# A change to a kernel

A Trainium2 kernel in raw Bass for eight cores. Each change is traced through the code before it is run; then its result is given, and at the end why.

## The inputs

From the reference program:

~~~python
D_MODEL = 1024
BATCH = 4
SEQ = 8192
DEPTH = 1
N_MEM = 256
HEAD_DIM = 64
N_ATTN_HEADS = 8
N_MEM_HEADS = 4
POOL_WINDOWS = (2, 4, 8, 16)
N_POOL_GROUPS = 4
POOL_GROUP_DIM = 64
D_ATTN = N_ATTN_HEADS * HEAD_DIM
D_POOL = N_POOL_GROUPS * POOL_GROUP_DIM
D_XMEM = N_MEM_HEADS * HEAD_DIM
D_MIX = D_ATTN + D_POOL + D_XMEM
D_IN = 3 * D_ATTN + D_POOL + D_XMEM
DILATED = ((128, 1), (512, 4), (2048, 16))
BLK = 128
D_FF = 4 * D_MODEL
EPS = 1e-6
kernel_name = 'hymba_dilated_pool_memory_layer'
def setup_inputs(seed: int = 0) -> dict:
    key = jax.random.key(seed)
    ks = jax.random.split(key, 13)
    def nrm(k, shape, fan_in):
        return jax.random.normal(k, shape, jnp.float32) * (fan_in ** -0.5)
    def gain(k, shape):
        return 1.0 + 0.1 * jax.random.normal(k, shape, jnp.float32)
    return {
        'x': jax.random.normal(ks[0], (BATCH, SEQ, D_MODEL), jnp.float32),
        'mem': jax.random.normal(ks[1], (BATCH, N_MEM, D_MODEL), jnp.float32),
        'g_mix': gain(ks[2], (DEPTH, D_MODEL)),
        'w_in': nrm(ks[3], (DEPTH, D_MODEL, D_IN), D_MODEL),
        'g_mem': gain(ks[4], (DEPTH, D_MODEL)),
        'w_mem_kv': nrm(ks[5], (DEPTH, D_MODEL, 2 * D_XMEM), D_MODEL),
        'w_pool': nrm(ks[6], (DEPTH, N_POOL_GROUPS, POOL_GROUP_DIM, POOL_GROUP_DIM), POOL_GROUP_DIM),
        'pool_scale': gain(ks[7], (DEPTH, D_POOL)),
        'w_out': nrm(ks[8], (DEPTH, D_MIX, D_MODEL), D_MIX),
        'g_ffn': gain(ks[9], (DEPTH, D_MODEL)),
        'w_ff1': nrm(ks[10], (DEPTH, D_MODEL, D_FF), D_MODEL),
        'w_ff2': nrm(ks[11], (DEPTH, D_FF, D_MODEL), D_FF),
        'g_final': gain(ks[12], (D_MODEL,)),
    }
~~~

## The kernel

This version passes the check below. Parts that the changes do not touch are left out, as marked.

~~~python
import math
import numpy as np
from contextlib import ExitStack
import concourse.bass as bass
import concourse.mybir as mybir
from concourse.bass_utils import run_bass_kernel_spmd
F32 = mybir.dt.float32
BF16 = mybir.dt.bfloat16
AF = mybir.ActivationFunctionType
ALU = mybir.AluOpType
D = 1024
SEQ = 8192
NB = 4
TOK = 512
NHALO = 4
NOWN = 8
NT = NHALO + NOWN
LAST = NT - 1
EPS = 1e-6
NRING = 3
KSLOTS = 2
NPB = 4
NBATCH = 24
P_V, P_K, P_Q, P_UM = 0, 1, 2, 3
P_WOUT = 4
P_FF1 = 6
P_FF2 = 14
P_KVM = 22
NPIECES = 23
G_MIX, G_FFN, G_FIN, G_MEM = 0, 1, 2, 3
SLOT = {P_V: 0, P_UM: 1, P_K: 2}
PROJ = {"v": P_V, "k": P_K, "q": P_Q, "u": P_UM}
KORD = (6, 7, 4, 5, 0, 1, 2, 3)
PARTS = ((0, 256), (256, 384), (384, 512))
NRAW = 8
class Signal:
    def __init__(self, sem, known):
        self.sem, self.known = sem, known
        self.value, self.after, self.passed = 0, {}, {}
    def up(self, event, by=1):
        self.value += by
        self.after[event] = self.value
        return self.sem, by
    def wait_ge(self, engine, event):
        value = self.known[event] if self.known else 1
        if self.passed.get(str(engine.engine), 0) < value:
            self.passed[str(engine.engine)] = value
            engine.wait_ge(self.sem, value)
    def wait_last(self, engine):
        engine.wait_ge(self.sem, max(self.known.values()) if self.known else 1)
def xbuf(j):
    return (1, 0, 2, 1, 0, 1)[j] if j <= NHALO + 1 else (j + 1) % 2
def merged(groups, side):
    side = sorted(side, key=lambda t: t[0])
    out, p = [], 0
    for s, g in enumerate(groups):
        while p < len(side) and side[p][0] <= s:
            out += side[p][1]
            p += 1
        out += g
    for _, g in side[p:]:
        out += g
    return out
# ... lines 64 to 83 left out
PIECES = ring_pieces()
POOL_STEPS = {True: 14, False: 10}
def pos_square(kind, j, at, pitch):
    return [(at + pitch * k, [("sq", kind, j, k)]) for k in range(8)]
def pos_norm(kind, j, at, pitch):
    return [(at + pitch * k, [("norm", kind, j, k)]) for k in range(8)]
def ends_pair(i):
    return i in (1, 3) or (i >= 4 and (i - 4) % 5 == 4)
def out_chunk(i):
    return 6 + i // 2 if i < 4 else (i - 4) // 5
def pos_attention(j, pitch, at=0):
    out = []
    for i in range(0, NBATCH, 2):
        p0 = at + pitch * i
        out.append((p0, [("front", j, i), ("front", j, i + 1)]))
        out.append((p0 + 2, [("back", j, i, "pool")]))
        out.append((p0 + (4 if ends_pair(i) else 3), [("back", j, i + 1, "pool")]))
        out += [(p0 + 4, [("shiftk", j, out_chunk(b))]) for b in (i, i + 1) if ends_pair(b) and i >= 4 and j < LAST]
    return out
def issues(order):
    out, n = [], 3
    for step in order:
# ... lines 106 to 116 left out
def halo_order():
# ... lines 118 to 123 left out
    for q in range(4):
        o += [("castw", P_K, q, "act"), ("ksweep", 0, q)]
    o += [("castw", P_V, 0, "act"), ("castw", P_V, 1, "dve"), ("castw", P_V, 2, "act"), ("stat", "mix", 0),
          ("castw", P_V, 3, "dve"), ("column", 0)]
    o += [("kout", 0, ol) for ol in range(4)] + [("vsweep", 0, q) for q in range(4)] + [("vrest", 0)]
    o += [("chunk", 1, k) for k in range(8)] + [("xload", "sp", 4, "h")]
    o += [("vout", 0, b) for b in (3, 0, 1, 2)] + [("hput", 0)] + [("ksweep", 1, q) for q in range(4)]
    o += [("stat", "mix", 1), ("column", 1)] + [("kout", 1, ol) for ol in range(4)]
    o += [("chunk", 2, k) for k in range(8)] + [("vsweep", 1, q) for q in range(4)] + [("vrest", 1)]
    o += [("chunk", 3, k) for k in range(2)] + [("vout", 1, b) for b in (3, 0, 1, 2)] + [("hput", 1)]
    o += [("ksweep", 2, q) for q in range(3)] + [("stat", "mix", 2), ("column", 2), ("loadum",), ("ksweep", 2, 3)]
    o += [("chunk", 3, k) for k in range(2, 8)] + [("kout", 2, ol) for ol in range(4)]
    o += [("vsweep", 2, q) for q in range(4)] + [("stat", "mix", 3)] + [("norm", "mix", 3, k) for k in range(8)]
    o += [("vrest", 2), ("loadmem",)]
    o += [("vout", 2, b) for b in (3, 0, 1, 2)] + [("hput", 2)] + [("ksweep", 3, q) for q in range(4)]
    o += [("sq", "mix", 4, k) for k in range(4)] + [("kout", 3, 0), ("kout", 3, 1)]
    o += [("sq", "mix", 4, k) for k in range(4, 8)] + [("kout", 3, 2), ("kout", 3, 3)]
    o += [("vsweep", 3, q) for q in range(4)] + [("stat", "mix", 4), ("margin",)]
    o += [("norm", "mix", 4, k) for k in range(8)] + [("vrest", 3), ("xload", "sp", 5, "h")]
    o += [("vout", 3, b) for b in range(4)] + [("vread", 3), ("hget",)]
    return o
def first_projections():
    j = NHALO
    groups = [[("usweep", q)] for q in range(4)] + [[("proj", j, "v", b, 2)] for b in range(4)]
    groups[-1] = groups[-1] + [("vread", j)]
    groups += [[("proj", j, n, ol, 2)] for n in "kq" for ol in range(4)] + [[("mem", n)] for n in range(4)]
    side = [(8, [("writeback",)])]
    side += pos_square("mem", 0, 0, 0.3) + [(5, [("stat", "mem", 0)])] + pos_norm("mem", 0, 5.2, 0.3)
    side += pos_square("mix", j + 1, 7, 0.5) + [(15, [("stat", "mix", j + 1)])] + pos_norm("mix", j + 1, 15.3, 0.5)
    side += [(5.5 + 0.6 * n, [("pool", j, n)]) for n in range(POOL_STEPS[True] + 1)] + [(16.5, [("maps", j)])]
    return merged(groups, side) + [("xload", "pool", j, "r"), ("xload", "pool", j + 2, "h")]
# ... lines 155 to 158 left out
    for name, ol in (("k", 0), ("k", 1), ("q", 0), ("k", 2), ("q", 1), ("k", 3)):
        left += [(0, ("proj", j, name, ol, 0)), (9 + 5 * ol, ("proj", j, name, ol, 1))]
    o, used, fronts, kept = [], 0, 0, None
    def fill(n):
        while n and left and fronts >= left[0][0]:
            step = left.pop(0)[1]
            if step[2] == "k" and step[4] == 1:
                o.append(("shiftk", NHALO, step[3]))
            o.append(step)
            n -= 1
# ... lines 169 to 194 left out
    first, last = j == NHALO, j == LAST
# ... lines 196 to 219 left out
    def release():
        now = list(held)
        held.clear()
        held.extend(("rawsq",) + g[1:] for g in now if g[0] == "scale")
        return now
# ... lines 225 to 239 left out
    first, last = j == NHALO, j == LAST
# ... lines 241 to 272 left out
def full_order():
    o = halo_order() + first_projections() + first_attention()
    for j in range(NHALO, NT):
        o += mix_order(j) + ffn_order(j)
    return issues(o)
def mm_banks(order):
    out, n = {}, 0
    for step in order:
# ... lines 281 to 284 left out
        elif name in ("mem", "wout", "ff1", "ff2part"):
# ... lines 286 to 297 left out
def score_banks(order):
    out, n = {}, 0
    for step in order:
        if step[0] in ("front", "maps") or step[:2] == ("stat", "ffn") and step[2] > NHALO:
            out[step] = n % 2
            n += 1
    return out
# ... lines 305 to 309 left out
    for step in order:
# ... lines 311 to 322 left out
def piece_end(step):
    name = step[0]
    if name == "wout" and step[2] % 4 == 3 or name == "ff1" and step[2] % 4 == 3:
        return step
    if name == "ff2" and step[3] % 2 == 1 and step[4] == 1:
        return step[:4]
    if name == "proj" and step[4] and step[3] == 3:
        return step[:4]
    return None
def emit(nc, known):
    order = full_order()
    MM, SC, SQB = mm_banks(order), score_banks(order), square_buffers(order)
    PIECE = {}
    for n, (pi, j, _, _) in enumerate(PIECES[3:], 3):
        PIECE[pi, j] = n
    def din(name, shape, dtype=F32):
        return nc.dram_tensor(name, shape, dtype, kind="ExternalInput").ap()
    xh = din("xh", [NHALO + NOWN, 128, 8, TOK])
    xr = din("xr", [NOWN, 128, 8, TOK])
# ... lines 342 to 347 left out
    cwpool = din("cwpool", [128, 2, 128])
    csm = din("csm", [128, 8])
    cpc = din("cpc", [128, 2, 16])
    outd = nc.dram_tensor("out", [NOWN, 128, 8, TOK], F32, kind="ExternalOutput").ap()
    sc = nc.dram_tensor("wscratch", [NPIECES, 128, 4096], BF16).ap()
    vs = nc.dram_tensor("vscratch", [3, TOK, 768], BF16).ap()
    vsh = nc.dram_tensor("hscratch", [NHALO - 1, TOK, 768], BF16).ap()
    signals = {}
    with ExitStack() as es:
        def sb(name, shape, dtype):
            return es.enter_context(nc.sbuf_tensor(name, shape, dtype))
        def psum(name, shape, dtype):
            return es.enter_context(nc.psum_tensor(name, shape, dtype))
        def signal(name):
            signals[name] = Signal(es.enter_context(nc.semaphore(name)), known.get(name))
            return signals[name]
        ring = [sb(f"ring{i}", [128, 4096], BF16) for i in range(NRING)]
        KT = sb("KT", [128, 4, KSLOTS * TOK], BF16)
        Vd1 = sb("Vd1", [128, 5, 4 * 192], BF16)
        Vd4 = sb("Vd4", [128, KSLOTS, 4, 4 * 192], BF16)
        K16 = sb("K16", [128, 4, 16, 3, 32], BF16)
        V16 = sb("V16", [128, 16, 4 * 192], BF16)
        Q = sb("Q", [128, 4, 16, 32], BF16)
        QM = sb("QM", [128, 2, TOK], BF16)
        U = sb("U", [128, 2, 16 + TOK], F32)
# ... lines 373 to 378 left out
        X = [sb(f"X{i}", [128, 8, TOK], F32) for i in range(2)]
# ... lines 380 to 395 left out
        colr = [sb(f"colr{i}", [128, 4], F32) for i in range(2)]
# ... lines 397 to 405 left out
        half = [scb[i // 2][:, i % 2, :] for i in range(4)]
# ... lines 407 to 413 left out
        RAW = ["P0", "P1", "P2", "P3", "rt0", "rt1", "sq0", "sq1"]
# ... lines 415 to 421 left out
        ring_back = [signal(f"ring_back{s}") for s in range(NRING)]
        q_in, q_back, kvm_in, mem_in = signal("q_in"), signal("q_back"), signal("kvm_in"), signal("mem_in")
        const_in, gc_in, csm_in, cpc_in = signal("const_in"), signal("gc_in"), signal("csm_in"), signal("cpc_in")
        col_in = [signal(f"col_in{i}") for i in range(2)]
        v_out = {q: [signal(f"v_out_{q}{b}") for b in range(4)] for q in ("sp", "pool")}
        v_in = {q: [signal(f"v_in_{q}{i}") for i in range(2)] for q in ("sp", "pool")}
        v16_in, hput_in = signal("v16_in"), [signal(f"hput{i}") for i in range(NHALO - 1)]
        stored = [[signal(f"stored{i}_{h}") for h in range(2)] for i in range(2)]
        last_io = [signal(f"last{k}") for k in range(8)]
        keyed, valued_h, summed_pe = signal("halo_keys"), signal("halo_values"), signal("norm_sums")
        margined, used_u = signal("halo_u"), signal("first_u")
        mm_done, scored, weighed, mapped = signal("mm_done"), signal("scored"), signal("weighed"), signal("mapped")
        gained_a, squared, rooted, copied_a = signal("gained_a"), signal("squared"), signal("rooted"), signal("copied_a")
        cast_a, exped, denom, relued = signal("cast_a"), signal("exped"), signal("denom"), signal("relued")
        raw_sq, split_a, y_pooled = signal("raw_sq"), signal("split_a"), signal("y_pooled")
        gained_v, summed, normed, copied_v = signal("gained_v"), signal("summed"), signal("normed"), signal("copied_v")
        cast_v, masked, numer, resid = signal("cast_v"), signal("masked"), signal("numer"), signal("resid")
        relu_sq, scaled, split_v, pooled = signal("relu_sq"), signal("scaled"), signal("split_v"), signal("pooled")
        set_v, v_copied, finished, y_last = signal("set_v"), signal("v_copied"), signal("finished"), signal("y_last")
        filled, y_mixed, shifted = signal("filled"), signal("y_mixed"), signal("shifted")
        pe, act, dve, pool, sp = nc.tensor, nc.scalar, nc.vector, nc.gpsimd, nc.sync
        queue = {"sp": sp, "pool": pool, "act": act}
        back_of = {P_V: (ring_back[0], P_V), P_UM: (ring_back[1], P_UM), P_K: (ring_back[2], P_K), P_Q: (q_back, P_Q)}
        back_of |= {pi: (ring_back[n % NRING], n) for n, (pi, _, _, back) in enumerate(PIECES) if back}
        def h_of(j):
            return h2T if j <= NHALO + 1 and j % 2 == 1 else hT
        def tokens(kind, j):
            return PARTS[j] if kind == "part" else (0, 256) if kind == "mem" else (0, TOK)
        def acc_of(kind, j):
            lo, hi = tokens(kind, j)
            if kind == "mem":
                return val[:, lo:hi]
            return (acc[j % 2] if kind == "mix" and j <= NHALO + 1 else acc[1] if kind in ("fin", "part") else acc[0])[:, lo:hi]
        def x_of(kind, j):
            lo, hi = tokens(kind, j)
            if kind == "mem":
                return memf
            return X[LAST % 2][:, :, lo:hi] if kind == "part" else X[xbuf(j)] if kind == "mix" else X[j % 2]
        def x_landed(engine, j, k):
            if j <= 1:
                xq_in[xbuf(j)][k // 2].wait_ge(engine, ("h", j))
            else:
                x_in["sp" if j <= NHALO + 1 else "pool", xbuf(j), k // 4].wait_ge(engine, ("h", j))
        def h_ready(j, k):
            if j < NHALO - 1:
                (gained_a if k % 2 == 0 else gained_v).wait_ge(pe, ("mix", j, k))
            else:
                normed.wait_ge(pe, ("mix", j, k))
        def landed(n):
            (ring_in if PIECES[n][2] else ring_cast)[n % NRING].wait_ge(pe, n)
        def slot_free(engine, n, ended):
            mm_done.wait_ge(engine, ended)
            old = PIECES[n - NRING][0]
            if n < 2 * NRING or PIECES[n - NRING][3]:
                back_of[old][0].wait_ge(engine, back_of[old][1])
        def has_terms(kind, j):
            return kind == "mix" and j > NHALO + 1 or kind == "ffn" and NHALO < j < LAST
# ... lines 479 to 508 left out
        def tensor_program():
            free = {}
            def take(*banks):
                for bank in banks:
                    for done, event in free.pop(bank, ()):
                        done.wait_ge(pe, event)
            def product(out, lhs, rhs, k, n):
                return pe.matmul(out, lhsT=lhs, rhs=rhs, start=k == 0, stop=k == n - 1)
            def halo_tokens(j, k, b):
                t = h_of(j)[:, k, :]
                return t.rearrange("p (a s) -> p a s", s=4)[:, :, b] if j < NHALO - 1 else t[:, b * 128:(b + 1) * 128]
            def halo_values(j, ks, bs):
                bank = ["ob0", "ob1", "mm1", "mm0"]
                out = [ob[0], ob[1], mm[1], mm[0]]
                w = ring[SLOT[P_V]][:].rearrange("p (k c) -> p k c", k=8)
                for k in ks:
                    (cast_v if k // 2 % 2 else cast_a).wait_ge(pe, (P_V, k // 2))
                    h_ready(j, k)
                    for b in bs:
                        if k == 0:
                            take(bank[b])
                        ins = product(out[b][:], halo_tokens(j, k, b), w[:, k, :], k, 8)
                        if k == 7:
                            ins.then_inc(*valued_h.up((j, b)))
                            free[bank[b]] = [(copied_a, ("v", j, b))]
            def a_ready(j, f):
                if j in (NHALO, LAST) and f < NRAW:
                    raw_sq.wait_ge(pe, (j, f))
                else:
                    relu_sq.wait_ge(pe, (j, f))
            for step in order:
# ... lines 540 to 545 left out
                elif name == "ksweep":
                    _, j, q = step
                    w = ring[SLOT[P_K]][:].rearrange("p (k c) -> p k c", k=8)
                    for k in (2 * q, 2 * q + 1):
                        cast_a.wait_ge(pe, (P_K, k // 2))
                        h_ready(j, k)
                        for ol in range(4):
# ... lines 553 to 651 left out
                elif name == "front":
# ... lines 653 to 658 left out
                    else:
                        pr = (i - 4) // 5
                        (copied_v if j == NHALO + 1 else copied_a).wait_ge(pe, ("k", j, pr))
                        copied_a.wait_ge(pe, ("q", j, pr))
                        if i == 8 and j > NHALO:
                            shifted.wait_ge(pe, (j - 1, 3))
                    for c0, nc_, l, q in bt["qk"]:
                        for hh in range(2):
# ... lines 667 to 675 left out
                elif name == "back":
                    _, j, i, _ = step
                    bt, P = batch(j, i), Pbuf[i % NPB]
                    if i >= 4:
                        filled.wait_ge(pe, "last")
                        n = (i - 4) % 5
                        if n < 2 and j == NHALO + 1:
                            v_copied.wait_ge(pe, 3)
                        elif n < 2:
                            copied_a.wait_ge(pe, ("v", j, 3))
                            if j == NHALO:
                                set_v.wait_ge(pe, ("v", j, 3))
                        elif n == 2:
                            v_in["sp" if j <= NHALO + 1 else "pool"][j % 2].wait_ge(pe, j)
                            if j == NHALO:
                                v_in["sp"][(j - 1) % 2].wait_ge(pe, j - 1)
                        elif n == 4:
                            v16_in.wait_ge(pe, j - 2)
                        masked.wait_ge(pe, (j, i))
                    else:
                        set_v.wait_ge(pe, "vmA")
                        exped.wait_ge(pe, (j, i))
                    n = len(bt["pv"])
                    for hh in range(2):
# ... lines 700 to 795 left out
        def scalar_program():
# ... lines 797 to 802 left out
            def square(kind, j, k):
                buf, (lo, hi) = SQB[kind, j, k], tokens(kind, j)
                for done, event in free.get(buf, ()):
                    done.wait_ge(act, event)
                act.activation(out=wide[buf][:, 0:hi - lo], in_=x_of(kind, j)[:, k, :], func=AF.Square).then_inc(
                    *squared.up((kind, j, k)))
                if (kind, j, k) != ("part", len(PARTS) - 1, 7):
                    free[buf] = [(summed, (kind, j, max(k, 1)))]
            for step in order:
# ... lines 812 to 835 left out
                elif name == "split" and step[3] % 2 == 0:
# ... lines 837 to 840 left out
                    else:
                        split_v.wait_ge(act, (kind, j, 1))
                    act.copy(out=thirds[n // 2], in_=acc_of(kind, j)).then_inc(*split_a.up((kind, j, n)))
                elif name == "stat":
                    _, kind, j = step
# ... lines 846 to 858 left out
                    act.activation(out=a, in_=a, func=AF.Exp, scale=-0.5).then_inc(*rooted.up((kind, j)))
                elif name == "column":
                    j = step[1]
                    rooted.wait_ge(act, ("mix", j))
                    if j == 2:
                        copied_a.wait_ge(act, ("v", 0, 2))
                    act.dma_start(out=colr[j % 2][:], in_=acc_of("mix", j)[0:1, :].rearrange("o (a s) -> o a s", s=4)
                                  ).then_inc(*col_in[j % 2].up(j, 16))
                elif name == "castw" and step[3] == "act":
                    _, pi, h, _ = step
                    staged_in[pi][h].wait_ge(act, pi)
                    act.copy(out=ring[SLOT[pi]][:, 1024 * h:1024 * h + 1024], in_=staged[pi][h]).then_inc(
                        *cast_a.up((pi, h)))
                elif name == "kout" and step[1] == NHALO - 1:
                    _, j, ol = step
                    keyed.wait_ge(act, (j, ol))
                    act.copy(out=KT[:, ol, j % KSLOTS * TOK:(j % KSLOTS + 1) * TOK], in_=half[ol]).then_inc(*copied_a.up(("k", j, ol)))
                elif name == "vout":
                    _, j, b = step
                    bank = (ob[0], ob[1], mm[1], mm[0])[b][:].rearrange("p (c s d) -> p c s d", c=4, s=2)
                    valued_h.wait_ge(act, (j, b))
                    if j < NHALO - 1:
                        col_in[j % 2].wait_ge(act, j)
                        if j == 2:
                            hput_in[0].wait_ge(act, 0)
                        act.activation(out=Vd4[:, j % 2, b, :].rearrange("p (c s d) -> p c s d", c=4, s=3)[:, :, 0::2, :],
                                       in_=bank, func=AF.Copy, scale=colr[j % 2][:, b:b + 1]).then_inc(
                            *copied_a.up(("v", j, b)))
                    else:
                        act.copy(out=Vd1[:, (4 * j + b) % 5, :].rearrange("p (c s d) -> p c s d", c=4, s=3)[:, :, 0::2, :],
                                 in_=bank).then_inc(*copied_a.up(("v", j, b)))
                elif name == "usweep" and step[1] == 3:
                    for ol in range(4):
# ... lines 892 to 895 left out
                        else:
                            ins = act.copy(out=QM[:, ol - 2, :].rearrange("p (r c) -> p r c", r=16),
                                           in_=half[ol].rearrange("p (c r) -> p r c", r=16))
                        ins.then_inc(*copied_a.up(("u", NHALO, ol)))
                elif name == "proj" and step[4]:
                    _, j, what, i, _ = step
                    bank = mm[MM[step[:4]]]
                    if what == "v" and j != NHALO + 1:
# ... lines 904 to 908 left out
                        act.copy(out=Vd1[:, (4 * j + i) % 5, :].rearrange("p (c s d) -> p c s d", c=4, s=3)[:, :, 0::2, :],
                                 in_=bank[:].rearrange("p (c s d) -> p c s d", c=4, s=2)).then_inc(*copied_a.up((what, j, i)))
                    elif what == "k" and j != NHALO + 1:
                        mm_done.wait_ge(act, step[:4])
# ... lines 913 to 1001 left out
        def vector_program():
# ... lines 1003 to 1022 left out
            for step in order:
                name = step[0]
                if name == "chunk":
                    _, j, k = step
                    if j < NHALO - 1 and k % 2 == 1:
# ... lines 1028 to 1031 left out
                        dve.tensor_scalar(out=h_of(j)[:, k, :], in0=X[xbuf(j)][:, k, :], scalar1=gc[:, G_MIX, k:k + 1],
                                          scalar2=None, op0=ALU.mult).then_inc(*gained_v.up(("mix", j, k)))
                    add_square("mix", j, k)
                elif name == "sq":
# ... lines 1036 to 1045 left out
                    dve.tensor_copy(out=ring[SLOT[pi]][:, 1024 * h:1024 * h + 1024], in_=staged[pi][h]).then_inc(
                        *cast_v.up((pi, h)))
                elif name == "kout" and step[1] < NHALO - 1:
                    _, j, ol = step
                    keyed.wait_ge(dve, (j, ol))
                    rooted.wait_ge(dve, ("mix", j))
                    dve.tensor_tensor(out=K16[:, ol, :, j, :], in0=acc_of("mix", j).rearrange("p (i r) -> p r i", r=16),
                                      in1=half[ol].rearrange("p (i r) -> p r i", r=16), op=ALU.mult).then_inc(
                        *copied_v.up(("k", j, ol)))
                elif name == "margin":
                    set_v.wait_ge(dve, "U")
                    margined.wait_ge(dve, 1)
                    for ol in range(2):
                        dve.tensor_copy(out=U[:, ol, 0:16], in_=half[1][:, 16 * ol:16 * ol + 16]).then_inc(
                            *copied_v.up(("margin", ol)))
                elif name == "norm":
# ... lines 1062 to 1069 left out
                    dve.scalar_tensor_tensor(out=out, in0=x, scalar=gc[:, g, k:k + 1], in1=acc_of(kind, j), op0=ALU.mult,
                                             op1=ALU.mult).then_inc(*normed.up((kind, j, k)))
                elif name == "proj" and step[4]:
                    _, j, what, i, _ = step
                    bank = mm[MM[step[:4]]]
                    if what == "v" and j == NHALO:
                        copied_a.wait_ge(dve, (what, j, i))
                        dve.memset(Vd1[:, (4 * j + i) % 5, :].rearrange("p (c s d) -> p c s d", c=4, s=3)[:, :, 1, :],
                                   1.0).then_inc(*set_v.up((what, j, i)))
# ... lines 1079 to 1101 left out
                elif name == "front" and step[2] >= 4:
# ... lines 1103 to 1105 left out
                    P = Pbuf[i % NPB][0:bt["keys"]].rearrange("p h (a q) -> p h a q", a=a)
# ... lines 1107 to 1170 left out
        def pool_step(j, n):
            W = 16 + TOK
# ... lines 1173 to 1214 left out
        def load_x(q, j, kind, h):
# ... lines 1216 to 1230 left out
            source = xh[j] if kind == "h" else xr[j - NHALO]
            queue[q].dma_start(out=X[i][:, 4 * h:4 * h + 4, :], in_=source[:, 4 * h:4 * h + 4, :]).then_inc(
                *x_in[q, i, h].up((kind, j), 16))
        def put_v(q, j, b):
            e = queue[q]
            if j >= NHALO + 2:
                v16_in.wait_ge(e, j - 3)
            if j in (NHALO, NHALO + 1):
                set_v.wait_ge(e, ("v", j, b))
            else:
                copied_a.wait_ge(e, ("v", j, b))
            source = vt[:, b, :] if j == NHALO + 1 else Vd1[:, (4 * j + b) % 5, :]
            e.dma_start(out=vs[j % 3][b * 128:(b + 1) * 128, :], in_=source).then_inc(*v_out[q][b].up(j, 16))
        def get_v(q, j):
            e = queue[q]
            for b in range(4):
                v_out[q][b].wait_ge(e, j)
            if j > NHALO:
                weighed.wait_ge(e, (j - 1, NBATCH - 1, 1))
            else:
                hput_in[j - 2].wait_ge(e, j - 2)
            e.dma_start(out=Vd4[:, j % KSLOTS, :, :].rearrange("p r e -> p (r e)"),
                        in_=vs[j % 3].rearrange("(c r) e -> c (r e)", r=4)).then_inc(*v_in[q][j % 2].up(j, 16))
        def far_values(j):
            source = vs[j % 3] if j >= NHALO - 1 else vsh[j]
            pool.dma_start(out=V16[32 * (j % 3):32 * (j % 3) + 32, :, :].rearrange("p r e -> p (r e)"),
                           in_=source.rearrange("(i r) e -> i (r e)", r=16)).then_inc(*v16_in.up(j, 16))
        def gpsimd_program():
            ended = None
            csm_in.wait_ge(pool, "scales")
            for s in range(2):
                for r in range(4):
                    pool.tensor_copy(out=Vd4[:, s, r, :].rearrange("p (c s d) -> p c s d", c=4, s=3)[:, :, 1, :],
# ... lines 1264 to 1269 left out
            for step in order:
# ... lines 1271 to 1280 left out
                    pool.dma_start(out=aT_lo, in_=wall[P_Q]).then_inc(*q_in.up(P_Q, 16))
                    pool.dma_start(out=aT_hi, in_=wall[P_KVM]).then_inc(*kvm_in.up(P_KVM, 16))
                    pool.dma_start(out=wpool[:], in_=cwpool).then_inc(*const_in.up("pool map", 16))
                    pool.dma_start(out=E1[:], in_=cE1).then_inc(*const_in.up("near masks", 16))
                    pool.dma_start(out=E4[:], in_=cE4).then_inc(*const_in.up("middle masks", 16))
                    pool.dma_start(out=M16[:], in_=cM16).then_inc(*const_in.up("all", 16))
                elif name == "hget":
                    cast_v.wait_ge(pool, (P_V, 3))
                    cast_a.wait_ge(pool, (P_V, 2))
                    for j in range(NHALO - 1):
                        hput_in[j].wait_ge(pool, j)
                        far_values(j)
                elif name == "shiftk":
                    _, j, pr = step
                    scored.wait_ge(pool, (j, 4 + 5 * pr + 4))
                    pool.tensor_copy(out=K16[:, pr, :, (j - 1) % 3, :],
                                     in_=KT[:, pr, (j - 1) % 2 * TOK:((j - 1) % 2 + 1) * TOK].rearrange("p (i r) -> p r i", r=16)
                                     ).then_inc(*shifted.up((j, pr)))
                elif name == "shift":
                    j = step[1]
# ... lines 1301 to 1307 left out
                elif name == "back" and ends_pair(step[2]) and step[3] == "pool":
# ... lines 1309 to 1315 left out
                    numer.wait_ge(pool, (j, i, 1))
                    pool.tensor_tensor(out=yT[:, ch, :], in0=val[:], in1=den[:], op=ALU.mult).then_inc(*y_mixed.up((j, ch)))
                elif name == "issue" and not PIECES[step[1]][2]:
                    n = step[1]
# ... lines 1320 to 1330 left out
        def sync_program():
            ended = None
            for h in range(4):
                sp.dma_start(out=X[xbuf(0)][:, 2 * h:2 * h + 2, :], in_=xh[0][:, 2 * h:2 * h + 2, :]).then_inc(
                    *xq_in[xbuf(0)][h].up(("h", 0), 16))
            for pi in (P_K, P_V):
# ... lines 1337 to 1339 left out
            for h in range(4):
                sp.dma_start(out=X[xbuf(1)][:, 2 * h:2 * h + 2, :], in_=xh[1][:, 2 * h:2 * h + 2, :]).then_inc(
                    *xq_in[xbuf(1)][h].up(("h", 1), 16))
            for h in range(2):
                sp.dma_start(out=X[xbuf(2)][:, 4 * h:4 * h + 4, :], in_=xh[2][:, 4 * h:4 * h + 4, :]).then_inc(
                    *x_in["sp", xbuf(2), h].up(("h", 2), 16))
            sp.dma_start(out=cpc_t[:], in_=cpc).then_inc(*cpc_in.up("counts", 16))
            for step in order:
# ... lines 1348 to 1353 left out
                        load_x("sp", step[2], step[3], h)
                elif name == "vout" and step[1] == NHALO - 1:
                    filled.wait_ge(sp, "last")
                    put_v("sp", NHALO - 1, step[2])
                elif name == "proj" and step[4] and step[2] == "v" and step[1] <= NHALO + 1:
                    put_v("sp", step[1], step[3])
                elif name == "hput":
                    j = step[1]
                    copied_a.wait_ge(sp, ("v", j, 2))
                    filled.wait_ge(sp, "last")
                    sp.dma_start(out=vsh[j].rearrange("(c r) e -> c (r e)", r=4),
                                 in_=Vd4[:, j % 2, :, :].rearrange("p r e -> p (r e)")).then_inc(*hput_in[j].up(j, 16))
                elif name == "vread" and step[1] <= NHALO + 1:
                    get_v("sp", step[1])
                elif name == "writeback":
                    mm_done.wait_ge(sp, ("proj", NHALO, "v", 3))
                    for pi in (P_V, P_K, P_UM):
                        s = SLOT[pi]
# ... lines 1372 to 1403 left out
def build_nc():
    known = emit(bass.Bass("TRN2", target_bir_lowering=False), {})
    nc = bass.Bass("TRN2", target_bir_lowering=False)
    assert emit(nc, known) == known
    return nc
# ... lines 1409 to 1429 left out
    E1 = E1.reshape(128, 8, 2, 8, 16).transpose(0, 1, 2, 4, 3).reshape(128, 8, 2, 128)
    E4 = E4[:, :, ::-1].reshape(128, 8, 2, 32, 4).transpose(0, 1, 2, 4, 3).reshape(128, 8, 2, 128)
    return [np.ascontiguousarray(t.astype(np.float32)) for t in (E1, E4, M16)]
def _feature_major(t, perm):
    n = t.shape[0] // TOK
    t = t.reshape(n, TOK, 8, 128)
    if perm:
        t = t.reshape(n, TOK // 16, 16, 8, 128).transpose(0, 2, 1, 3, 4).reshape(n, TOK, 8, 128)
    return np.ascontiguousarray(t.transpose(0, 3, 2, 1))
def _unpack(o):
    n = o.shape[0]
    t = o.transpose(0, 3, 2, 1).reshape(n, 16, TOK // 16, D).transpose(0, 2, 1, 3)
    return np.ascontiguousarray(t).reshape(n * TOK, D)
def _prepare_inputs(x, mem, g_mix, w_in, g_mem, w_mem_kv, w_pool, pool_scale, w_out, g_ffn, w_ff1, w_ff2, g_final):
    f = lambda a: np.ascontiguousarray(np.asarray(a, dtype=np.float32))
# ... lines 1445 to 1448 left out
    def piece_k(w):
        return w.reshape(8, 128, 512).transpose(1, 0, 2).reshape(128, 4096)
# ... lines 1451 to 1470 left out
    for core in range(8):
        b, half = core // 2, core % 2
        xh = np.zeros(((NHALO + NOWN) * TOK, D), np.float32)
# ... lines 1474 to 1483 left out
                w = wins[2 * ch + hf]
                csm[64 * hf:64 * hf + 64, 3 + ch] = 1.0 / w
                if half == 0:
                    t = np.arange(16)
                    cpc[64 * hf:64 * hf + 64, ch, :] = (w / np.minimum(t + 1, w))[None, :]
        m = dict(shared)
        m.update(xh=_feature_major(xh, False), xr=_feature_major(xh[NHALO * TOK:], True),
                 memd=np.ascontiguousarray(mem[b].reshape(256, 8, 128).transpose(2, 1, 0)), csm=csm, cpc=cpc)
        in_maps.append(m)
    return in_maps
_NC_CACHE = {}
def kernel(x, mem, g_mix, w_in, g_mem, w_mem_kv, w_pool, pool_scale, w_out, g_ffn, w_ff1, w_ff2, g_final):
    in_maps = _prepare_inputs(x, mem, g_mix, w_in, g_mem, w_mem_kv, w_pool, pool_scale, w_out, g_ffn, w_ff1, w_ff2,
                              g_final)
    if "nc" not in _NC_CACHE:
        _NC_CACHE["nc"] = build_nc()
    nc = _NC_CACHE["nc"]
    res = run_bass_kernel_spmd(nc, in_maps, core_ids=list(range(8)))
    out = np.zeros((NB, SEQ, D), np.float32)
    for core in range(8):
        b, half = core // 2, core % 2
        out[b, half * (SEQ // 2):(half + 1) * (SEQ // 2)] = _unpack(res.results[core]["out"])
    return out
~~~

## The check

Each version is built for the chip and then run in the instruction-level simulator with its race detector on. The run must end, and the outputs must be finite and agree with the reference within bounds. A version can fail by a data race, a semaphore race, a deadlock, NaN or inf, wrong values, a read of memory that it has not written, or a refusal by the build. The simulator fills memory that was never written with NaN and refuses most reads of bytes that still belong to an earlier tile.

## Change 1, to the kernel above

~~~diff
--- before.py
+++ after.py
@@ -127,20 +127,20 @@
           ("castw", P_V, 3, "dve"), ("column", 0)]
     o += [("kout", 0, ol) for ol in range(4)] + [("vsweep", 0, q) for q in range(4)] + [("vrest", 0)]
     o += [("chunk", 1, k) for k in range(8)] + [("xload", "sp", 4, "h")]
-    o += [("vout", 0, b) for b in (3, 0, 1, 2)] + [("hput", 0)] + [("ksweep", 1, q) for q in range(4)]
+    o += [("vout", 0, b) for b in (3, 0, 1, 2)] + [("spread", 0)] + [("ksweep", 1, q) for q in range(4)]
     o += [("stat", "mix", 1), ("column", 1)] + [("kout", 1, ol) for ol in range(4)]
     o += [("chunk", 2, k) for k in range(8)] + [("vsweep", 1, q) for q in range(4)] + [("vrest", 1)]
-    o += [("chunk", 3, k) for k in range(2)] + [("vout", 1, b) for b in (3, 0, 1, 2)] + [("hput", 1)]
-    o += [("ksweep", 2, q) for q in range(3)] + [("stat", "mix", 2), ("column", 2), ("loadum",), ("ksweep", 2, 3)]
+    o += [("chunk", 3, k) for k in range(2)] + [("vout", 1, b) for b in (3, 0, 1, 2)]
+    o += [("ksweep", 2, q) for q in range(3)] + [("stat", "mix", 2), ("column", 2), ("loadum",), ("spread", 1), ("ksweep", 2, 3)]
     o += [("chunk", 3, k) for k in range(2, 8)] + [("kout", 2, ol) for ol in range(4)]
     o += [("vsweep", 2, q) for q in range(4)] + [("stat", "mix", 3)] + [("norm", "mix", 3, k) for k in range(8)]
     o += [("vrest", 2), ("loadmem",)]
-    o += [("vout", 2, b) for b in (3, 0, 1, 2)] + [("hput", 2)] + [("ksweep", 3, q) for q in range(4)]
+    o += [("vout", 2, b) for b in (3, 0, 1, 2)] + [("spread", 2)] + [("ksweep", 3, q) for q in range(4)]
     o += [("sq", "mix", 4, k) for k in range(4)] + [("kout", 3, 0), ("kout", 3, 1)]
     o += [("sq", "mix", 4, k) for k in range(4, 8)] + [("kout", 3, 2), ("kout", 3, 3)]
     o += [("vsweep", 3, q) for q in range(4)] + [("stat", "mix", 4), ("margin",)]
     o += [("norm", "mix", 4, k) for k in range(8)] + [("vrest", 3), ("xload", "sp", 5, "h")]
-    o += [("vout", 3, b) for b in range(4)] + [("vread", 3), ("hget",)]
+    o += [("vout", 3, b) for b in range(4)] + [("vread", 3)]
     return o
 def first_projections():
     j = NHALO
@@ -351,7 +351,6 @@
     outd = nc.dram_tensor("out", [NOWN, 128, 8, TOK], F32, kind="ExternalOutput").ap()
     sc = nc.dram_tensor("wscratch", [NPIECES, 128, 4096], BF16).ap()
     vs = nc.dram_tensor("vscratch", [3, TOK, 768], BF16).ap()
-    vsh = nc.dram_tensor("hscratch", [NHALO - 1, TOK, 768], BF16).ap()
     signals = {}
     with ExitStack() as es:
         def sb(name, shape, dtype):
@@ -425,7 +424,7 @@
         col_in = [signal(f"col_in{i}") for i in range(2)]
         v_out = {q: [signal(f"v_out_{q}{b}") for b in range(4)] for q in ("sp", "pool")}
         v_in = {q: [signal(f"v_in_{q}{i}") for i in range(2)] for q in ("sp", "pool")}
-        v16_in, hput_in = signal("v16_in"), [signal(f"hput{i}") for i in range(NHALO - 1)]
+        v16_in = signal("v16_in")
         stored = [[signal(f"stored{i}_{h}") for h in range(2)] for i in range(2)]
         last_io = [signal(f"last{k}") for k in range(8)]
         keyed, valued_h, summed_pe = signal("halo_keys"), signal("halo_values"), signal("norm_sums")
@@ -438,7 +437,7 @@
         cast_v, masked, numer, resid = signal("cast_v"), signal("masked"), signal("numer"), signal("resid")
         relu_sq, scaled, split_v, pooled = signal("relu_sq"), signal("scaled"), signal("split_v"), signal("pooled")
         set_v, v_copied, finished, y_last = signal("set_v"), signal("v_copied"), signal("finished"), signal("y_last")
-        filled, y_mixed, shifted = signal("filled"), signal("y_mixed"), signal("shifted")
+        filled, y_mixed, shifted, spread = signal("filled"), signal("y_mixed"), signal("shifted"), signal("spread")
         pe, act, dve, pool, sp = nc.tensor, nc.scalar, nc.vector, nc.gpsimd, nc.sync
         queue = {"sp": sp, "pool": pool, "act": act}
         back_of = {P_V: (ring_back[0], P_V), P_UM: (ring_back[1], P_UM), P_K: (ring_back[2], P_K), P_Q: (q_back, P_Q)}
@@ -515,8 +514,7 @@
             def product(out, lhs, rhs, k, n):
                 return pe.matmul(out, lhsT=lhs, rhs=rhs, start=k == 0, stop=k == n - 1)
             def halo_tokens(j, k, b):
-                t = h_of(j)[:, k, :]
-                return t.rearrange("p (a s) -> p a s", s=4)[:, :, b] if j < NHALO - 1 else t[:, b * 128:(b + 1) * 128]
+                return h_of(j)[:, k, b * 128:(b + 1) * 128]
             def halo_values(j, ks, bs):
                 bank = ["ob0", "ob1", "mm1", "mm0"]
                 out = [ob[0], ob[1], mm[1], mm[0]]
@@ -690,7 +688,10 @@
                             if j == NHALO:
                                 v_in["sp"][(j - 1) % 2].wait_ge(pe, j - 1)
                         elif n == 4:
-                            v16_in.wait_ge(pe, j - 2)
+                            if j == NHALO:
+                                spread.wait_ge(pe, (NHALO - 2, 3))
+                            else:
+                                v16_in.wait_ge(pe, j - 2)
                         masked.wait_ge(pe, (j, i))
                     else:
                         set_v.wait_ge(pe, "vmA")
@@ -862,7 +863,7 @@
                     rooted.wait_ge(act, ("mix", j))
                     if j == 2:
                         copied_a.wait_ge(act, ("v", 0, 2))
-                    act.dma_start(out=colr[j % 2][:], in_=acc_of("mix", j)[0:1, :].rearrange("o (a s) -> o a s", s=4)
+                    act.dma_start(out=colr[j % 2][:], in_=acc_of("mix", j)[0:1, :].rearrange("o (s a) -> o a s", s=4)
                                   ).then_inc(*col_in[j % 2].up(j, 16))
                 elif name == "castw" and step[3] == "act":
                     _, pi, h, _ = step
@@ -880,7 +881,7 @@
                     if j < NHALO - 1:
                         col_in[j % 2].wait_ge(act, j)
                         if j == 2:
-                            hput_in[0].wait_ge(act, 0)
+                            spread.wait_ge(act, (0, 3))
                         act.activation(out=Vd4[:, j % 2, b, :].rearrange("p (c s d) -> p c s d", c=4, s=3)[:, :, 0::2, :],
                                        in_=bank, func=AF.Copy, scale=colr[j % 2][:, b:b + 1]).then_inc(
                             *copied_a.up(("v", j, b)))
@@ -1049,8 +1050,8 @@
                     _, j, ol = step
                     keyed.wait_ge(dve, (j, ol))
                     rooted.wait_ge(dve, ("mix", j))
-                    dve.tensor_tensor(out=K16[:, ol, :, j, :], in0=acc_of("mix", j).rearrange("p (i r) -> p r i", r=16),
-                                      in1=half[ol].rearrange("p (i r) -> p r i", r=16), op=ALU.mult).then_inc(
+                    dve.tensor_tensor(out=K16[:, ol, :, j, :], in0=acc_of("mix", j).rearrange("p (r i) -> p r i", r=16),
+                                      in1=half[ol].rearrange("p (r i) -> p r i", r=16), op=ALU.mult).then_inc(
                         *copied_v.up(("k", j, ol)))
                 elif name == "margin":
                     set_v.wait_ge(dve, "U")
@@ -1248,13 +1249,12 @@
             if j > NHALO:
                 weighed.wait_ge(e, (j - 1, NBATCH - 1, 1))
             else:
-                hput_in[j - 2].wait_ge(e, j - 2)
+                spread.wait_ge(e, (j - 2, 3))
             e.dma_start(out=Vd4[:, j % KSLOTS, :, :].rearrange("p r e -> p (r e)"),
                         in_=vs[j % 3].rearrange("(c r) e -> c (r e)", r=4)).then_inc(*v_in[q][j % 2].up(j, 16))
         def far_values(j):
-            source = vs[j % 3] if j >= NHALO - 1 else vsh[j]
             pool.dma_start(out=V16[32 * (j % 3):32 * (j % 3) + 32, :, :].rearrange("p r e -> p (r e)"),
-                           in_=source.rearrange("(i r) e -> i (r e)", r=16)).then_inc(*v16_in.up(j, 16))
+                           in_=vs[j % 3].rearrange("(i r) e -> i (r e)", r=16)).then_inc(*v16_in.up(j, 16))
         def gpsimd_program():
             ended = None
             csm_in.wait_ge(pool, "scales")
@@ -1284,12 +1284,13 @@
                     pool.dma_start(out=E1[:], in_=cE1).then_inc(*const_in.up("near masks", 16))
                     pool.dma_start(out=E4[:], in_=cE4).then_inc(*const_in.up("middle masks", 16))
                     pool.dma_start(out=M16[:], in_=cM16).then_inc(*const_in.up("all", 16))
-                elif name == "hget":
+                elif name == "spread":
+                    j = step[1]
                     cast_v.wait_ge(pool, (P_V, 3))
-                    cast_a.wait_ge(pool, (P_V, 2))
-                    for j in range(NHALO - 1):
-                        hput_in[j].wait_ge(pool, j)
-                        far_values(j)
+                    copied_a.wait_ge(pool, ("v", j, 2))
+                    for y in range(4):
+                        pool.tensor_copy(out=V16[32 * j:32 * j + 32, y::4, :],
+                                         in_=Vd4[32 * y:32 * y + 32, j % 2, :, :]).then_inc(*spread.up((j, y)))
                 elif name == "shiftk":
                     _, j, pr = step
                     scored.wait_ge(pool, (j, 4 + 5 * pr + 4))
@@ -1357,12 +1358,6 @@
                     put_v("sp", NHALO - 1, step[2])
                 elif name == "proj" and step[4] and step[2] == "v" and step[1] <= NHALO + 1:
                     put_v("sp", step[1], step[3])
-                elif name == "hput":
-                    j = step[1]
-                    copied_a.wait_ge(sp, ("v", j, 2))
-                    filled.wait_ge(sp, "last")
-                    sp.dma_start(out=vsh[j].rearrange("(c r) e -> c (r e)", r=4),
-                                 in_=Vd4[:, j % 2, :, :].rearrange("p r e -> p (r e)")).then_inc(*hput_in[j].up(j, 16))
                 elif name == "vread" and step[1] <= NHALO + 1:
                     get_v("sp", step[1])
                 elif name == "writeback":
@@ -1487,7 +1482,8 @@
                     t = np.arange(16)
                     cpc[64 * hf:64 * hf + 64, ch, :] = (w / np.minimum(t + 1, w))[None, :]
         m = dict(shared)
-        m.update(xh=_feature_major(xh, False), xr=_feature_major(xh[NHALO * TOK:], True),
+        far = (NHALO - 1) * TOK
+        m.update(xh=np.concatenate([_feature_major(xh[:far], True), _feature_major(xh[far:], False)]), xr=_feature_major(xh[NHALO * TOK:], True),
                  memd=np.ascontiguousarray(mem[b].reshape(256, 8, 128).transpose(2, 1, 0)), csm=csm, cpc=cpc)
         in_maps.append(m)
     return in_maps
~~~

### Trace

1. The hunks in order.
   - `halo_order`: `hput` 0, 1 and 2 become `spread`; `spread 1` moves behind `loadum`; `hget` goes.
   - The DRAM tensor `vsh` and the three `hput` semaphores go; one semaphore `spread` arrives.
   - `halo_tokens`: contiguous 128-column slices for every j.
   - PE `back` at n == 4: for j = 4 the wait is `spread` (2,3) in place of `v16_in` 2.
   - `column`: the acc row is read as "(s a)".
   - `vout` at j = 2 waits `spread` (0,3).
   - `kout` for j < 3: "(i r)" becomes "(r i)" on acc and `half`.
   - `get_v` for j = 3 and 4 waits `spread` (1,3) and (2,3).
   - `far_values` reads `vs` only.
   - gpsimd: four `tensor_copy` per j from `Vd4` to `V16`.
   - sync: the `hput` block goes.
   - Host: `xh` blocks 0–2 are packed with perm True.

2. Host order. `_feature_major(..., True)` reshapes 512 tokens to (32, 16) and transposes to (16, 32), so token 16i + r sits at position 32r + i. `far` is 3·512 = 1536 rows, giving 3 blocks; the other 9 stay natural, so the concatenation has 12 = NHALO + NOWN blocks. Block 3, which feeds `Vd1`, `KT` and in all likelihood the margin, keeps its order. `xr` starts at block 4 and is unchanged.

3. Keys. K16[:, ol, :, j, :] has shape [128, 16, 32], indexed (r, i). "p (r i) -> p r i" with r=16 puts position 32r + i at (r, i), which is token 16i + r. The former "(i r)" on natural order named the same token. acc is built column by column from the same permuted x, so its column matches `half`'s. The values are equal.

4. Values in `Vd4`. Slice b takes positions 128b to 128b+127. Partition p = 32y + i is position 32(4b + y) + i, hence r = 4b + y and token 16i + 4b + y. The scale must be acc[128b + p]. "o (s a) -> o a s" with s=4 gives colr[a, s] = acc[128s + a], and `vout` uses `colr[..][:, b:b+1]`. It matches for b = 0 and for b = 3.

5. The copy into `V16`. Required: V16[32j + i, r] = token 16i + r of block j. The copy writes V16[32j:32j+32, y::4, :], that is r = y, y+4, y+8, y+12, from Vd4[32y:32y+32, j%2, 0..3, :]. Index b pairs with r = y + 4b, as step 4 needs. For j=1, y=2, b=3: source partitions 64–95, slot 1; destination partitions 32–63, r = 14. Both sides are [32, 4, 768]. For y=3 the last index is 15, inside 16. j = 0, 1, 2 cover partitions 0–95 and all 16 r.

6. Is the operand legal? Both memories are SBUF, which GpSimd may use; dtypes are bf16 and starts are multiples of 32 partitions. Partition comes from dim 0 and the later steps stay inside the row (3072 elements, then 1), as the Trainium skill's SBUF page asks. Source and destination start at different partitions; the skill states no ban on that.

7. The `column` DMA. The last source dim now steps 128 fp32 elements inside partition 0; the destination is [128, 4]. The skill's DMA page says a strided last dim lowers to one descriptor per element: 512 here, about 32 per engine over 16 engines, far under 65,535. It is slower but legal by that page. The completion count stays 16 on `col_in`.

8. Are the 64-column halves and the ones in `Vd4` written before `spread` reads them? `copied_a.wait_ge(pool, ("v", j, 2))` names the last of the `vout` order (3, 0, 1, 2), and ACT is strict FIFO, so all four blocks are written. The ones come from the Pool fill at the top of `gpsimd_program`. `hput` waited `filled` "last" on sp; `spread` prints no such wait. The skill's GPSIMD page warns that consecutive Pool instructions do not order the Q7 cores across partitions. The fill's operands span all 128 partitions, while a copy of 32 source partitions writes elsewhere, so which core reads a given partition is not stated. Question: is this an unordered read?

9. Testing that. The fills stand at the head of Pool's stream. Before spread 0 reads, Pool must pass a wait on `copied_a` ("v",0,2), which needs weight casts, eight value chunks and a column DMA. The fills are far back by then, though timing is no formal order. Lines 1264–1269 hold the rest of the fills and may hold a wait; they are left out. The printed lines give one engine, its queue order and a long semaphore wait between. This stays a small risk rather than a finding.

10. `V16` as a landing place. `hget` waited `cast_v` (P_V,3) and `cast_a` (P_V,2), which suggests P_V staging shares those bytes. `spread` keeps the first. For the second: PE `halo_values` waits `cast_a` (P_V, k//2) for k = 4, 5 before `valued_h`; ACT waits `valued_h` before `copied_a` ("v", j, 2); Pool waits that. So both ACT casts precede spread 0. Whether some further buffer shares `V16` while blocks 1 and 2 are processed lies in left-out allocation lines.

11. Reuse of `Vd4`. Slot 0: block 0, then block 2. `vout` 2 waits `spread` (0,3), value 4, after Pool's four reads. Slot 1: `get_v("sp", 3)` waits (1,3), value 8. Slot 0 again: `get_v("sp", 4)` waits (2,3), value 12. All increments come from Pool by 1 in program order, so no wait can be met by a different increment.

12. Readers of `V16`. PE at j = 4, n == 4 waits `spread` (2,3) = 12, which follows all twelve copies. At j = 5 it waits `v16_in` 3, now the first event, value 16. `put_v` for j = 6 waits `v16_in` 3, which still exists. `far_values(3)` overwrites partitions 0–31; its caller is left out and is not changed by the diff. No printed line asks for `v16_in` 0, 1 or 2: `j - 2` starts at 3 and `j - 3` at 3.

13. Waits gone with `hput`. sp no longer waits `copied_a` for blocks 0–2 nor `filled` there. `put_v("sp", 3, b)` has its own `filled.wait_ge(sp, "last")` and `copied_a` wait, and `Signal.passed` is rebuilt in each emission, so neither is suppressed. `load_x` carries its own waits in left-out lines.

14. Deadlock. Each `spread` waits only on steps earlier in the list. `vout` 2 needs spread 0, which stands before `loadum`. `get_v` 3 needs spread 1, behind `loadum` on Pool but well before `vread 3`. No printed wait points forward, so no cycle appears.

15. Weighing. Index algebra agrees for K16, `colr`, `Vd4` and `V16`, and every slot reuse has a wait. The riskiest new access is the Pool write into `V16` over the P_V staging, closed by `cast_v.wait_ge(pool, (P_V, 3))` with `copied_a.wait_ge(pool, ("v", j, 2))`. The dropped `filled` wait and hidden aliases leave some room for a race. The forecast is a pass.

Verdict before the run: it passes the check (chance of passing: 81 in 100).

### Result

The version was refused by the build.

~~~text
ValueError: Your last dimension for acc0 ap.ap=[[512, 1], [1, 128], [128, 4]] isn't contiguous! This results in O(n) DMAs for 1 element each. Fix or silence with `dma_start(..., allow_slow_non_contiguous=True)` or `with nc.allow_non_contiguous_dma(reason=...)`, which add [1, 1] padding
  line 1495, in kernel: _NC_CACHE["nc"] = build_nc()
  line 1400, in build_nc: known = emit(bass.Bass("TRN2", target_bir_lowering=False), {})
  line 1394, in emit: scalar_program()
  line 866, in scalar_program: act.dma_start(out=colr[j % 2][:], in_=acc_of("mix", j)[0:1, :].rearrange("o (s a) -> o a s", s=4)
~~~

## Trying a fix

The build refuses the source of the `column` DMA: `acc0` has pattern [[512, 1], [1, 128], [128, 4]]. Change 1's view "o (s a) -> o a s" makes the last dimension step 128 elements, where "(a s)" stepped 1. Step 7 saw the stride but took it for legal. The repair tried here is to give each partition four adjacent scales while block j keeps partition 32y + i for `spread`. Storing token 16i + 4b + y at position 4(32y + i) + b does so. The host packing, `halo_tokens`, `column` and both `kout` inputs must agree on it; silencing the refusal or splitting the DMA keeps single-element runs. `spread` also lost the `filled` wait: its copy starts at source partition 32y, so Q7 cores can read ones another core filled. That wait returns.

~~~diff
--- before.py
+++ after.py
@@ -515,5 +515,6 @@
                 return pe.matmul(out, lhsT=lhs, rhs=rhs, start=k == 0, stop=k == n - 1)
             def halo_tokens(j, k, b):
-                return h_of(j)[:, k, b * 128:(b + 1) * 128]
+                t = h_of(j)[:, k, :]
+                return t.rearrange("p (a s) -> p a s", s=4)[:, :, b] if j < NHALO - 1 else t[:, b * 128:(b + 1) * 128]
             def halo_values(j, ks, bs):
                 bank = ["ob0", "ob1", "mm1", "mm0"]
@@ -864,5 +865,5 @@
                     if j == 2:
                         copied_a.wait_ge(act, ("v", 0, 2))
-                    act.dma_start(out=colr[j % 2][:], in_=acc_of("mix", j)[0:1, :].rearrange("o (s a) -> o a s", s=4)
+                    act.dma_start(out=colr[j % 2][:], in_=acc_of("mix", j)[0:1, :].rearrange("o (a s) -> o a s", s=4)
                                   ).then_inc(*col_in[j % 2].up(j, 16))
                 elif name == "castw" and step[3] == "act":
@@ -1051,6 +1052,7 @@
                     keyed.wait_ge(dve, (j, ol))
                     rooted.wait_ge(dve, ("mix", j))
-                    dve.tensor_tensor(out=K16[:, ol, :, j, :], in0=acc_of("mix", j).rearrange("p (r i) -> p r i", r=16),
-                                      in1=half[ol].rearrange("p (r i) -> p r i", r=16), op=ALU.mult).then_inc(
+                    dve.tensor_tensor(out=K16[:, ol, :, j, :].rearrange("p (b y) i -> p b y i", b=4),
+                                      in0=acc_of("mix", j).rearrange("p (y i b) -> p b y i", y=4, b=4),
+                                      in1=half[ol].rearrange("p (y i b) -> p b y i", y=4, b=4), op=ALU.mult).then_inc(
                         *copied_v.up(("k", j, ol)))
                 elif name == "margin":
@@ -1287,4 +1289,5 @@
                 elif name == "spread":
                     j = step[1]
+                    filled.wait_ge(pool, "last")
                     cast_v.wait_ge(pool, (P_V, 3))
                     copied_a.wait_ge(pool, ("v", j, 2))
@@ -1484,5 +1487,6 @@
         m = dict(shared)
         far = (NHALO - 1) * TOK
-        m.update(xh=np.concatenate([_feature_major(xh[:far], True), _feature_major(xh[far:], False)]), xr=_feature_major(xh[NHALO * TOK:], True),
+        xf = xh[:far].reshape(NHALO - 1, TOK // 16, 4, 4, D).transpose(0, 3, 1, 2, 4).reshape(far, D)
+        m.update(xh=_feature_major(np.concatenate([xf, xh[far:]]), False), xr=_feature_major(xh[NHALO * TOK:], True),
                  memd=np.ascontiguousarray(mem[b].reshape(256, 8, 128).transpose(2, 1, 0)), csm=csm, cpc=cpc)
         in_maps.append(m)
~~~

The DMA source has unit step again, so the refusal goes. `halo_tokens` slice b takes position 4p + b and `colr` takes the same scale; K16 and V16 both place the token at r = 4b + y. New risks are the three free dimensions in the `kout` product and the Pool wait on `filled`, which needs its last increment ahead of `spread` 0, likely at the head. Hidden aliases of `V16` and the unreached Pool copies could still fail, but a pass is more likely. Chance of passing: 77 in 100.

The patched version failed with a data race.

~~~text
RaceCondition: Serialization hazard (Pool instruction with Q7 core 0 reading SBUF partitions 32-47 then Pool instruction with Q7 core 2 reading SBUF partitions 32-47): the earlier instruction is Pool instruction #34 and engine Pool is only synchronized with Pool instructions through #20 when the current instruction issues; two Q7 cores both reading, or both writing, the same 16 SBUF partitions at the same time can corrupt data and hang the Pool engine (seen on trn2 hardware). Make the Pool engine wait for the earlier instruction's completion before it issues the current one.
Earlier instruction:
I-17743 :  PL TensorCopy out=[dt.bfloat16@V16_set+787200:[[12288, 32], [3072, 4], [1, 768]]] in=[dt.bfloat16@Vd4_set+196608:[[6144, 32], [1, 3072]]]  update:S[spread]++1
Current instruction:
[cut]
~~~

### A second try, on top of the first

The first fault is gone: the build passes and the DMA is not named. The patch fell short of a second fault of change 1 that the refusal hid. The earlier instruction is a `spread` copy: output offset 787200 is 64·12288 + 768 and input offset 196608 is 32·6144, hence j = 2, y = 1. Cores are counted from the operand's start partition, so core 0 reads partitions 32-47. The current instruction, whose text is cut, has core 2 read them, as an operand starting at partition 0 does. Pool is synchronized only through #20, the copy is #34: `filled` orders what precedes the copies, nothing orders what follows. Pool must wait for their completion before its next compute instruction. A wait on (j, 3) after each group covers every follower, wherever its line stands.

~~~diff
--- before.py
+++ after.py
@@ -1295,4 +1295,5 @@
                         pool.tensor_copy(out=V16[32 * j:32 * j + 32, y::4, :],
                                          in_=Vd4[32 * y:32 * y + 32, j % 2, :, :]).then_inc(*spread.up((j, y)))
+                    spread.wait_ge(pool, (j, 3))
                 elif name == "shiftk":
                     _, j, pr = step
~~~

Pool waits for counts 4, 8 and 12, each raised wholly by its own copies already issued, so the wait cannot deadlock, and every later Pool instruction follows all twelve copies. Within a group the four reads use different partitions, and the writes to one range start at the same partition, so cores agree. The run has yet to show the rest: hidden aliases of `V16` and the permuted values, whose index algebra agrees. A pass is likely. Chance of passing: 82 in 100.

The patched version passed the check.

The run confirms the layout, the contiguous read and the order of the Pool copies together; the hunks of the first try were not run apart, and the patched version was not run on a chip. The second try adds one line, so the two runs show that this line removes the race. The patch cures both faults. It gives up Pool running ahead of its copies: the waits after groups 0 and 1 may order more than is needed, since the message named a copy of group 2. The first try's forecast guessed at left-out lines for where `filled` is raised. The instruction that met the copy is cut from the message, so its start at partition 0 is inferred from the core number.

## Why change 1 failed

The builder's rule, as its message puts it, is a contiguous last dimension in a `dma_start` unless the call, or a `with nc.allow_non_contiguous_dma(reason=...)` block around it, carries an override; the Trainium skill's DMA page gives the cost and the advice to rearrange. Before the change "(a s)" kept four adjacent elements per run.

The second fault has its own rule: in a Pool compute instruction the Q7 cores are counted from the operand's start partition, and two cores may not both read, or both write, the same 16 partitions at once. Queue order does not keep the cores apart, so a wait on the earlier instruction's completion or an explicit drain between them must. The copies of `spread` read from partition 32y on, so for y > 0 an instruction that reads all partitions gives the same ones to other cores. Before the change these values went through `hput` and `hget` by DMA, and no such copy stood in Pool's stream.

On a chip. The build refuses this version, so no program exists and nothing reaches a chip.

The trace in hindsight. Step 7 met the cause and closed it wrongly. It found that "The last source dim now steps 128 fp32 elements" and ended "It is slower but legal by that page". A page that gives a cost and a limit was taken as leave from the builder; whether `dma_start` accepts such a pattern without an override was never asked.

Step 9 closed too softly. `spread` on Pool had no wait on `filled`, and distance in the queue is not an order between Q7 cores; the Trainium skill's GPSIMD page asks for a semaphore wait. That side was not run without the wait, and a wait among the omitted fill lines could have covered it. Step 8 had asked about the cores only for what precedes the copies. The same question about the Pool instructions that follow them was not asked, and there the first try's run found the race.

To carry over. When a change permutes a `rearrange` inside a `dma_start`, write out the resulting [step, count] list and check that the last step is 1, or that the call carries the builder's override; a descriptor count below the engine limit does not show that the build accepts it. When it adds a Pool compute instruction, count the cores from each operand's start partition, for the instructions before it and for those after it. Where two different cores would both read or both write the same 16 partitions, or one would read what the other wrote, check for a completion wait between the two instructions.
